# A change to a kernel

A Trainium2 kernel in Tile. Each change is traced through the code before it is run; then its result is given, and at the end why.

## The inputs

From the reference program:

~~~python
D_MODEL = 1024
BATCH = 1
SEQ = 1024
DEPTH = 1
CONV_CH = D_MODEL
CONV_WIDTH = 31
N_HEADS = 16
HEAD_DIM = 64
ATTN_DIM = N_HEADS * HEAD_DIM
DILATION_GROUPS = ((128, 1), (512, 4), (2048, 16))
ATTN_BLOCK = 128
D_FF = 2816
FFN_CONV_WIDTH = 3
EPS = 1e-6
SPLITS = (2 * CONV_CH, 2 * CONV_CH + ATTN_DIM, 2 * CONV_CH + 2 * ATTN_DIM, 2 * CONV_CH + 3 * ATTN_DIM)
IN_COLS = 2 * CONV_CH + 3 * ATTN_DIM + 2 * D_MODEL
kernel_name = "hybrid_conformer_conv_dilated_attn_block"
_drawn_inputs = setup_inputs
def setup_inputs(seed: int = 0) -> dict:
    key = jax.random.key(seed)
    ks = jax.random.split(key, 18)
    f32 = jnp.float32
    def nrm(k, shape, scale):
        return jax.random.normal(k, shape, f32) * scale
    return {
        'x': nrm(ks[0], (BATCH, SEQ, D_MODEL), 1.0),
        'norm1_g': 1.0 + nrm(ks[1], (DEPTH, D_MODEL), 0.1),
        'w_in': nrm(ks[2], (DEPTH, D_MODEL, IN_COLS), D_MODEL ** -0.5),
        'gate_b': nrm(ks[3], (DEPTH, 2 * D_MODEL), 0.02),
        'conv_w': nrm(ks[4], (DEPTH, CONV_WIDTH, CONV_CH), CONV_WIDTH ** -0.5),
        'conv_b': nrm(ks[5], (DEPTH, CONV_CH), 0.02),
        'conv_norm_g': 1.0 + nrm(ks[6], (DEPTH, CONV_CH), 0.1),
        'w_conv_out': nrm(ks[7], (DEPTH, CONV_CH, D_MODEL), CONV_CH ** -0.5),
        'q_norm_g': 1.0 + nrm(ks[8], (DEPTH, HEAD_DIM), 0.1),
        'k_norm_g': 1.0 + nrm(ks[9], (DEPTH, HEAD_DIM), 0.1),
        'w_attn_out': nrm(ks[10], (DEPTH, ATTN_DIM, D_MODEL), ATTN_DIM ** -0.5),
        'w_out': nrm(ks[11], (DEPTH, D_MODEL, D_MODEL), D_MODEL ** -0.5),
        'norm2_g': 1.0 + nrm(ks[12], (DEPTH, D_MODEL), 0.1),
        'w_up': nrm(ks[13], (DEPTH, D_MODEL, 2 * D_FF), D_MODEL ** -0.5),
        'ffn_conv_w': nrm(ks[14], (DEPTH, FFN_CONV_WIDTH, 2 * D_FF), FFN_CONV_WIDTH ** -0.5),
        'ffn_conv_b': nrm(ks[15], (DEPTH, 2 * D_FF), 0.02),
        'w_down': nrm(ks[16], (DEPTH, D_FF, D_MODEL), D_FF ** -0.5),
    }
def setup_inputs(seed=0):
    import zlib
    import numpy as np
    out = dict(_drawn_inputs(seed))
    spreads = {}
    factors = {'gate_b': 8.0, 'conv_b': 4.126, 'q_norm_g': 4.121, 'k_norm_g': 3.58, 'ffn_conv_b': 4.043}
    for name, (base, spread) in spreads.items():
        noise = np.random.default_rng([zlib.crc32(name.encode()), seed]).standard_normal(out[name].shape)
        drawn = base * np.exp(spread * noise) if base else spread * noise
        out[name] = __import__('jax').numpy.asarray(drawn.astype(out[name].dtype))
    for name, factor in factors.items():
        out[name] = (out[name] * factor).astype(out[name].dtype)
    return out
~~~

## The kernel

This version passes the check below. Parts that the changes do not touch are left out, as marked.

~~~python
from collections import deque
from contextlib import ExitStack
import numpy as np
import concourse.bass as bass
import concourse.bacc as bacc
import concourse.tile as tile
from concourse import mybir
from concourse.bass_utils import run_bass_kernel_spmd
from concourse.masks import make_identity
from concourse._compat import with_exitstack
F32 = mybir.dt.float32
F32R = mybir.dt.float32r
# ... lines 13 to 17 left out
P = 128
# ... lines 19 to 54 left out
GATES_AT = (2, 4)
# ... lines 56 to 70 left out
def block_kernel(ctx: ExitStack, tc: tile.TileContext, x, xT, x0, g2, pack, mask,
# ... lines 72 to 75 left out
    wp = ctx.enter_context(tc.tile_pool(name="wp", bufs=1))
# ... lines 77 to 99 left out
        hi = wp.tile([P, 1024], F32R, tag="whi", bufs=4, name=f"hi_{name}")[:, : src.shape[1]]
        lo = wp.tile([P, 1024], F32R, tag="wlo", bufs=4, name=f"lo_{name}")[:, : src.shape[1]]
        split(hi, lo, src)
        return hi, lo
    def wpiece(src, name, raw=None):
        raw = stage(src, name) if raw is None else raw
# ... lines 106 to 192 left out
            hi = wp.tile([P, 1024], F32R, tag="whi", bufs=4, name=f"hi_{name}")
            lo = wp.tile([P, 1024], F32R, tag="wlo", bufs=4, name=f"lo_{name}")
# ... lines 195 to 301 left out
    if True:
# ... lines 303 to 335 left out
        for tt in range(4, 8):
# ... lines 337 to 339 left out
        for tt in range(2):
# ... lines 341 to 372 left out
        def high(half, k, scale=None):
            kw = {} if scale is None else {"scale": scale}
# ... lines 375 to 389 left out
        wfirst = [[wp.tile([P, 1024], F32R, tag=t, bufs=4, name=f"{t}_gv{n}") for n in range(4)] for t in ("whi", "wlo")]
# ... lines 391 to 671 left out
        def sums(n):
            v, g = raws[n][0], raws[n][1]
            s = raws[n][2] = wp.tile([P, 1024], F32, tag="raw", bufs=4, name=f"gs_{n}")
            (v0, v1), (g0, g1), (s0, s1) = ((t[:, 0:512], t[:, 512:]) for t in (v, g, s))
            tt_(s0, g0, g1, add)
            tt_(s1, s0, v0, sub)
            tt_(g0, v0, g0, sub)
            tt_(v1, v1, s1, sub)
# ... lines 680 to 856 left out
        slots = [[wp.tile([P, 1024], F32R, tag=f"w{a}", bufs=4, name=f"qkv_{a}{i}") for a in ("hi", "lo")]
                 for i in range(4)]
        slots.append([p1a.tile([P, 1024], F32R, name=f"qkv_{a}4") for a in ("hi", "lo")])
# ... lines 860 to 898 left out
        def value_raw(chunk, half, to, at=(0, 1)):
# ... lines 900 to 1061 left out
    if True:
# ... lines 1063 to 1236 left out
        slots = [(h, half, n) for h in range(H) for half in range(2) for n in range(4)]
        pts = {}
        late, done = [], None
        for tag, n, dt, bufs in (("pf", 512, F32, 2), ("p7", 512, F32, 2), ("p6", 384, F32, 2), ("p45", 512, F32, 2),
                                 ("p3", 512, F32, 2), ("p2", 384, F32, 2), ("p1", 256, F32, 2), ("p0", 128, F32, 2),
                                 ("st", 8, F32, 4), ("ph", 512, F32R, 3), ("pl", 512, F32R, 3), ("ot", 512, F32, 2)):
            laid[tag] = ready2(tag, [P, n], dt, bufs, f"{tag}_first")
        ENG = mybir.EngineType
        with tc.manual_schedule(engines={ENG.Activation, ENG.DVE, ENG.PE, ENG.Pool}):
            apart = lambda at: at % 8 in APART or not 0 <= at < len(slots)
            pend, at_ = [], []
            tied.update((f"gt{c}", spilled[i]) for c, i in zip(LATE, BEHIND_SPILL))
            for i, number in GATE_PIECES:
                with tc.issue_after(v_highs[i].ins), tc.issue_after(v_lows[i].ins):
                    if not number:
                        fill(1)
                    for _ in range(number):
                        one_piece()
            for at in range(len(slots) + BACK + 1):
                count[2] += 1
                cur = slots[at] if at < len(slots) else None
                front, behind = (FRONT[at % 8], BEHIND[at % 8] + (START[at] if at < BACK else 0)) if cur else TAIL
                new = []
                if cur is not None:
                    h, half, n = cur
                    place = at % 8
                    if place == 4:
                        statistics(h)
                    if at == FIRST_VALUES:
                        with tc.issue_after(queued[0].ins):
                            values(0)
                    elif place == VALUES and h:
                        values(h)
                    if place == 1 and 0 < h < H - 1:
                        tiles[h + 1] = head(h + 1)
                    at_[:] = [at]
                    new = score(h, tiles[h], SCORES[half][n])
                for unit in late:
                    share(*unit)
                if len(pieces) > 2 and apart(at):
                    piece_high(2)
                fill(front)
                for n, soon in enumerate(COPIES):
                    if at == 0 or cur is not None and at > 1 and (at - soon) % 8 == 0 and at - soon < len(slots):
                        by_residue((at - soon) // 8 if at else 0, n)
                if at == BACK + 1:
                    compare(0)
                flips = []
                if BACK <= at < len(slots) + BACK:
                    fh, fhalf, fn = slots[at - BACK]
                    if FLIPS[fhalf][fn]:
                        flips.append(flip(fh, fhalf, FLIPS[fhalf][fn]))
                pend.append(flips)
                while len(pend) > (DEEP if at < len(slots) + NEAR_END else 1):
                    for w in pend.pop(0):
                        done = weigh(*w) or done
                late = []
                if done is not None:
                    result(*done)
                    done = None
                for ago, ready in ((BACK - 3, combine), (BACK - 4, compare)):
                    if BACK <= at - ago < len(slots) and slots[at - ago][1:] == (1, 0):
                        ready(slots[at - ago][0])
                if at == BACK + 1:
                    combine(0)
                for unit in new:
                    powers(*unit)
                if cur is not None and half == 0:
                    late = new
                for ago, n0, send in ((2, 0, far_out), (1, 3, near_to_far), (READ, 0, far_to_near)):
                    if 0 <= at - ago < len(slots) and slots[at - ago][1:] == (1, n0):
                        send(slots[at - ago][0])
                if at == len(slots):
                    p2_cm.__exit__(None, None, None)
                    keep_cm.__exit__(None, None, None)
                    hb2.append(ctx.enter_context(tc.tile_pool(name="hb2a", bufs=1, reuse_waits="tile")))
                    oT = [[hb2[0].tile([P, KT, 512], F32R, tag=f"hb{a}0", name=f"oT{a}0")] for a in range(2)]
                    heads = [o_fetch(0, k) for k in range(0, KT - 2, 2)]
                if at - len(slots) in (4, 5, 8, 9, 10, 11, 12):
                    o_step(heads if at - len(slots) != 9 else [])
                if at == len(slots) + BACK - 4:
                    heads.append(o_fetch(0, KT - 2))
                if at == len(slots) + BACK - 1:
                    ao_raws = [stage(w_ao[c], f"ao{c}") for c in range(2)]
                    for k in (0, 2):
                        o_raws[1, k] = o_raw(1, k)
# ... lines 1323 to 1329 stand in the diff
                if apart(at + 1):
                    piece_high(2)
            for _ in gates:
                piece_low()
                piece_high()
                o_step(heads)
    p2b_cm.__exit__(None, None, None)
    psH_cm.__exit__(None, None, None)
    hb2.append(ctx.enter_context(tc.tile_pool(name="hb2b", bufs=1, reuse_waits="tile")))
    def hb2_tile(shape, dt, tag, name):
        return hb2[int(tag[3])].tile(shape, dt, tag=tag, name=name)
    pR_cm = tc.tile_pool(name="ph3r", bufs=1, side="right", reuse_waits="tile")
    pR = pR_cm.__enter__()
    p3e_cm = tc.tile_pool(name="ph3e", bufs=1, reuse_waits="tile")
    p3e = p3e_cm.__enter__()
    sub, add = ALU.subtract, ALU.add
    tt_ = lambda o, a, b, op: dve.tensor_tensor(out=o, in0=a, in1=b, op=op)
    if True:
        for a in range(2):
            oT[a].append(hb2_tile([P, KT, 512], F32R, f"hb{a}1", f"oT{a}1"))
        with tc.issue_after(settled_o[3].ins):
            ao_first += [wpiece(w_ao[c], f"ao{c}", ao_raws[1] if c == 1 else None) for c in range(1, 4)]
        gated = {}
        r1, r2 = (pR.tile([P, 4, 512], F32, name=f"m_r{i}") for i in range(2))
        fs, fh = p3e.tile([P, 1024], F32, name="form_s"), p3e.tile([P, 1024], F32R, name="form_h")
        def gate_pair(c, half):
            cs = slice(half * 512, half * 512 + 512)
            gg = p3e.tile([P, 2, 512], F32, tag="e", bufs=3, name=f"gg_{c}_{half}")
            gb, ya = gated[c, half] = gg[:, 0], gg[:, 1]
            sp.dma_start(gb, dgate[8 + c][:, cs])
            gated["last"] = sp.dma_start(ya, dya[c][:, cs])
            with tc.issue_after((read_out[H - 1, 1] if c or half else highs[-2]).ins):
                act.activation(gb, gb, AF.Sigmoid, bias=pk[:, C_GB + 8 + c : C_GB + 9 + c])
        for k in range(0, KT, 2):
            if k == KT - 2:
                gate_pair(0, 0)
            later = [o_fetch(1, k)]
            for _ in range(3):
                o_step(later)
        tok = {n: hb1.tile([P, 2, 4, 512], F32R, tag=f"hb{t}", name=f"m_{n}")
               for n, t in (("a11", "00"), ("s3", "01"), ("a12", "10"), ("a22", "11"))}
        def halves(n, k, src):
            split(tok[n][:, 0, k], tok[n][:, 1, k], src)
        def merge(c, w, half):
            if (c, half) not in gated:
                gate_pair(c, half)
            gb, ya = gated.pop((c, half))
            yp = bank_ps(f"yb_{c}_{half}")
            for _ in gemm_half(yp, w, oT, half):
                pass
            k = c % 4
            a, b = r1[:, k], r2[:, k]
            tt_(gb, yp, gb, ALU.mult)
            if c < 4 and not half:
                tt_(b, ya, gb, add)
                halves("a11", k, b)
            elif c < 4:
                tt_(a, ya, gb, add)
                tt_(b, b, a, sub)
                halves("s3", k, b)
            elif half:
                tt_(ya, ya, gb, add)
                halves("a22", k, ya)
                tt_(a, a, ya, add)
                tt_(b, ya, b, sub)
            else:
                tt_(ya, ya, gb, add)
                halves("a12", k, ya)
                halves("s1", k, a)
                halves("s2", k, b)
                tt_(b, ya, b, sub)
        def forms_ahead(f, v, g, s, h):
            l, r = HALVES
            high = lambda o, a: act.activation(o, a, AF.Copy)
            low = lambda o, a, hi: tt_(o, a, hi.bitcast(F32), sub)
            def send(i, *ts):
                for j, t in enumerate(ts):
                    sp.dma_start(dform[f][i + j].bitcast(F32), t.bitcast(F32) if t is h else t)
            if f:
                high(h, v)
# ... lines 1410 to 1429 left out
            send(2, h, g)
            yield
            high(h[:, l], v[:, r])
            yield
            low(h[:, r], v[:, r], h[:, l])
            send(4, h)
        def wo_raw(k, j, i):
            return stage(w_o[j, :, 4 * k + 2 * i : 4 * k + 2 * i + 2, :].rearrange("p a b -> p (a b)"), f"wo{k}{j}_{i}")
        two = lambda t: t.rearrange("p (a b) -> p a b", a=2)
        def wo_split(src, name):
            return [two(t) for t in wsplit(src, name)]
        for half in range(2):
            for c in range(4):
                merge(c, ao_first[c], half)
        ws = [wpiece(w_ao[c], f"ao{c}") for c in range(4, 8)]
        raw = [stage(w_up[f], f"fv{f}") for f in (0, FT, 2)]
        for c in range(4, 8):
            merge(c, ws[c - 4], 1)
            if c == 5:
                for _ in forms_ahead(0, raw[0], raw[1], fs, fh):
                    pass
        for n in ("s1", "s2"):
            tok[n] = hb2_tile([P, 2, 4, 512], F32R, "hb01" if n == "s1" else "hb11", f"m_{n}")
        for _ in forms_ahead(2, raw[2], None, None, fh):
            pass
        b21 = [wo_raw(1, 0, i) for i in range(2)]
        b11 = [wo_raw(0, 0, i) for i in range(2)]
        wof = {n: [] for n in ("b11", "b21")}
        for c in range(4, 8):
            merge(c, ws[c - 4], 0)
            n, src = (("b11", b11), ("b21", b21))[c // 6]
            if c == 5:
                wof[n] = [wo_split(src[i], f"{n}_{i}") for i in range(2)]
        wof["b21"] = [wo_split(b21[i], f"b21_{i}") for i in range(2)]
        tok["s4"] = hb2_tile([P, 2, 4, 512], F32R, "hb10", "m_s4")
        p3e_cm.__exit__(None, None, None)
        p3_cm = tc.tile_pool(name="ph3", bufs=1, reuse_waits="tile")
        p3 = p3_cm.__enter__()
        psW_cm = tc.tile_pool(name="psW", bufs=1, space=PSUM, reuse_waits="tile")
        psW = psW_cm.__enter__()
        ss2 = p3.tile([P, 8, 2], F32, name="ss2")
        junk = p3.tile([P, 512], F32, name="junk")
        rows = {}
        def row(t, pl):
            rows[t] = pl.tile([P, 2, 512], F32, name=f"x2_{t}")
            for j in (0, 1):
                sp.dma_start(rows[t][:, j], x[t * P : (t + 1) * P, j * 512 : j * 512 + 512])
        for t in range(5):
            row(t, p3)
        banks_a = [psW.tile([P, 512], F32, name=f"wa_{t}") for t in range(4)]
        banks_b = {}
        def transpose_raw(src, tt):
            th, c0 = tt // 4, (tt % 4) * P
            wide = big_ps(f"tq_{tt}") if tt < 6 else None
            for kh in range(2):
                ps = bank_ps(f"tq_{tt}_{kh}") if wide is None else wide[:, kh * 512 : kh * 512 + 512]
                for j in range(4):
                    pe.transpose(ps[:, j * P : (j + 1) * P], src[kh][:, j * P : (j + 1) * P], ident)
                if wide is None:
                    act.activation(raws[th][:, kh, :, c0 : c0 + P], ps.rearrange("p (a b) -> p a b", a=4), AF.Copy)
            if wide is not None:
                act.activation(raws[th][:, :, :, c0 : c0 + P], wide.rearrange("p (k a b) -> p k a b", k=2, a=4), AF.Copy)
        def left_high(c, kh):
            q = cols[c]
            act.activation(lefts[kh][:, 0, :, q], raws[0][:, kh, :, q], AF.Copy)
        def left_low(c, kh):
            q = cols[c]
            tt_(lefts[kh][:, 1, :, q], raws[0][:, kh, :, q], lefts[kh][:, 0, :, q].bitcast(F32), sub)
        def block(o, n, t, w, start, stop):
            ts = slice(t % 4 * P, t % 4 * P + P)
            th, tl = tok[n][:, 0], tok[n][:, 1]
            for k in range(4):
                wh, wl = (v[:, k % 2] for v in wof[w][k // 2])
                pe.matmul(o, th[:, k, ts], wh, start=start and k == 0, stop=False, skip_group_check=not start)
                pe.matmul(o, th[:, k, ts], wl, start=False, stop=False, skip_group_check=not start)
                end = pe.matmul(o, tl[:, k, ts], wh, start=False, stop=stop and k == 3, skip_group_check=not start)
            return end
        def add_row(t, j, ps, spare=None):
            tt_(rows[t][:, j], ps, rows[t][:, j], add)
            if spare is not None:
# ... lines 1510 to 1516 stand in the diff
        def wo_scaled(tt, s1):
            r = rows[tt]
            z = cst.tile([P, 512], F32, tag="f2", bufs=2, name=f"z_{tt}")
            new = int(tt < 4)
            for j, o in ((1 - new, r[:, 1 - new]), (new, z)):
                dve.scalar_tensor_tensor(out=o, in0=r[:, j], scalar=s1[:, 1:2], in1=gb2[:, j * 512 : j * 512 + 512],
                                         op0=ALU.mult, op1=ALU.mult)
            return (r[:, 0], z) if new else (z, r[:, 1])
        def up_weights(f):
            v = stage(w_up[f], f"uv{f}")
            return v, wsplit(v, f"uv{f}")
        def up_half(o, w, i):
            product(o, four(w[0])[:, 4 * i : 4 * i + 4], four(w[1])[:, 4 * i : 4 * i + 4], *left[i], True)
        def up_first(f, w):
            xz = big_ps(f"xz_{f}")
            for i in range(2):
                up_half(xz[:, i * 512 : i * 512 + 512], w, i)
            return xz
        def up_sums(f, v):
            g = stage(w_up[FT + f], f"ug{f}")
            s = wp.tile([P, 1024], F32, tag="raw", bufs=4, name=f"s12_{f}")
            a11, a12, a21, a22 = v[:, 0:512], v[:, 512:], g[:, 0:512], g[:, 512:]
            s1, s2 = s[:, 0:512], s[:, 512:]
            dve.tensor_tensor(out=s1, in0=a21, in1=a22, op=ALU.add)
            dve.tensor_tensor(out=s2, in0=s1, in1=a11, op=ALU.subtract)
            sw = wsplit(s, f"s12_{f}")
            dve.tensor_tensor(out=a21, in0=a11, in1=a21, op=ALU.subtract)
            gw = wsplit(g, f"s3g_{f}")
            dve.tensor_tensor(out=a12, in0=a12, in1=s2, op=ALU.subtract)
            return [four(t) for t in sw], [four(t) for t in gw], a12
        def fetched(f, i, name):
            hi = wp.tile([P, 1024], F32R, tag="whi", bufs=4, name=f"hi_{name}{f}")
            lo = wp.tile([P, 1024], F32R, tag="wlo", bufs=4, name=f"lo_{name}{f}")
            fetch(hi, dform[f][i])
            fetch(lo, dform[f][i + 1])
            return hi, lo
        def fetched4(f):
            hi = wp.tile([P, 1024], F32R, tag="whi", bufs=4, name=f"hi_s4_{f}")[:, 0:512]
            lo = wp.tile([P, 1024], F32R, tag="wlo", bufs=4, name=f"lo_s4_{f}")[:, 0:512]
            fetch(hi, dform[f][4][:, 0:512])
            fetch(lo, dform[f][4][:, 512:])
            return hi, lo
        cols = (slice(0, 256), slice(256, 512))
        sub, add = ALU.subtract, ALU.add
        def high(n, src, q):
            act.activation(blocks[n][:, 0, :, q], src, AF.Copy)
        def low(n, src, q):
            dve.tensor_tensor(out=blocks[n][:, 1, :, q], in0=src, in1=blocks[n][:, 0, :, q].bitcast(F32), op=sub)
        ENG = mybir.EngineType
        with tc.manual_schedule(engines={ENG.Activation, ENG.DVE, ENG.PE}):
            wsum = hb2_tile([P, 4, 1024], F32, "hb00", "wsum")
            b12 = [wo_raw(0, 1, i) for i in range(2)]
            b22 = [wo_raw(1, 1, i) for i in range(2)]
            t1, t2 = [wsum[:, i] for i in range(2)], [wsum[:, 2 + i] for i in range(2)]
            half_w = {}
            def w_part(n, i, src):
                hi, lo = (wp.tile([P, 1024], F32R, tag=f"w{a}", bufs=4, name=f"{a}_{n}_{i}") for a in ("hi", "lo"))
                act.activation(hi, src, AF.Copy)
                tt_(lo, src, hi.bitcast(F32), sub)
                wof.setdefault(n, []).append([two(hi), two(lo)])
            def s4_part(i):
                q = slice(2 * i, 2 * i + 2)
                split(tok["s4"][:, 0, q], tok["s4"][:, 1, q], r2[:, q])
            for m in range(20):
                p, t = divmod(m, 4)
                if p == 0:
                    block(banks_a[t], "a11", t, "b11", True, True)
                elif p == 1:
                    banks_b[t] = bank_ps(f"wb_{t}")
                    block(banks_b[t], "a12", t, "b21", True, True)
                else:
                    block(banks_a[t], ("s2", "s1", "s4")[p - 2], t, ("t2", "t1", "b22")[p - 2], False, True)
                q, u = divmod(m - 1, 4)
                if q == 0:
                    add_row(u, 0, banks_a[u])
                elif q == 1:
                    add_row(u, 0, banks_b[u], banks_b[u])
                elif q == 2:
                    add_row(4 + u, 0, banks_a[u])
                elif q == 3:
                    add_row(4 + u, 1, banks_a[u])
                elif q == 4:
                    add_row(u, 1, banks_a[u], banks_a[u])
                if m == 0:
                    for i in range(2):
                        tt_(t1[i], b12[i], b11[i], sub)
                if m in (1, 2):
                    tt_(t2[m - 1], b22[m - 1], t1[m - 1], sub)
                if m in (4, 5):
                    w_part("t2", m - 4, t2[m - 4])
                    s4_part(m - 4)
                if m == 5:
                    pR_cm.__exit__(None, None, None)
                    p3x_cm = tc.tile_pool(name="ph3x", bufs=1, reuse_waits="tile")
                    p3x = p3x_cm.__enter__()
                    for t in range(5, 8):
                        row(t, p3x)
                    gb2 = p3x.tile([P, D], F32, name="gb2")
                    sp.dma_start(gb2, bass.AP(tensor=g2.tensor, offset=g2.offset, ap=[[0, P], [1, D]]))
                    room = hb1.tile([P, 4, 1024], F32R, tag="hb00", name="form1")
                    for i in range(2):
                        sp.dma_start(room[:, i].bitcast(F32), w_up[1 + i * FT])
                    ahead = forms_ahead(1, *(room[:, i].bitcast(F32) for i in range(3)), room[:, 3])
                if m in (8, 9):
                    w_part("t1", m - 8, t1[m - 8])
                if m in (12, 13):
                    w_part("b22", m - 12, b22[m - 12])
                if m in (11, 14):
                    i = int(m == 14)
                    tt_(t1[i], b22[i], b12[i], sub)
                if m in (16, 17):
                    w_part("t3", m - 16, t1[m - 16])
                if m == 14:
                    b21 = [wo_raw(1, 0, i) for i in range(2)]
                if m in (18, 19):
                    tt_(t2[m - 18], b21[m - 18], t2[m - 18], sub)
                if m in FORM_AT:
                    next(ahead, None)
                if m == 18:
                    rstds = [wo_rstd(0)]
                if m == 19:
                    rstds.append(wo_rstd(1))
                    scaled = [wo_scaled(0, rstds[0])]
            for _ in ahead:
                pass
            add_row(3, 1, banks_a[3], banks_a[3])
            psW_cm.__exit__(None, None, None)
            psA[0] = ctx.enter_context(tc.tile_pool(name="psA2", bufs=2, space=PSUM, reuse_waits="tile"))
            raws = [hb2_tile([P, 2, 4, 512], F32, tag=f"hb{1 - a}0", name=f"h2raw{a}") for a in range(2)]
            lefts = [hb2_tile([P, 2, 4, 512], F32R, tag=f"hb{a}1", name=f"h2left{a}") for a in range(2)]
            left = [(lefts[i][:, 0], lefts[i][:, 1]) for i in range(2)]
            def seven(t):
                banks_b[t] = bank_ps(f"wc_{t}")
                block(banks_b[t], "s3", t, "t3", True, True)
            def fourth(t):
                block(banks_b[t], "a22", t, "t4", False, True)
            seven(4)
            raw0 = stage(w_up[0], "uv0")
            w0 = hb1.tile([P, 4, 1024], F32R, tag="hb10", name="uv0")
            w0 = w0[:, 0], w0[:, 1]
# ... lines 1657 to 1674 stand in the diff
            add_row(6, 1, banks_b[6], junk)
            seven(7)
            add_row(4, 0, banks_b[4], banks_b[4])
            tt_(w0[1], raw0, w0[0].bitcast(F32), sub)
            transpose_raw(scaled[3], 3)
            rstds.append(wo_rstd(4))
            left_low(0, 0)
            fourth(5)
            left_high(1, 0)
            add_row(7, 1, banks_b[7], junk)
            left_high(1, 1)
            scaled.append(wo_scaled(4, rstds[4]))
            left_low(0, 1)
            left_low(1, 0)
            fourth(6)
            add_row(5, 0, banks_b[5], banks_b[5])
            left_low(1, 1)
            rstds.append(wo_rstd(5))
            fourth(7)
            transpose_raw(scaled[4], 4)
            add_row(6, 0, banks_b[6], banks_b[6])
            scaled.append(wo_scaled(5, rstds[5]))
            s6 = wo_rstd(6)
            add_row(7, 0, banks_b[7], banks_b[7])
            x6 = wo_scaled(6, s6)
            s7 = wo_rstd(7)
            xz0 = big_ps("xz_0")
            up_half(xz0[:, 0:512], w0, 0)
            transpose_raw(scaled[5], 5)
            up_half(xz0[:, 512:1024], w0, 1)
            w1 = fetched(1, 5, "uv")
            w2 = fetched(2, 5, "uv")
            forms0 = [[four(t) for t in fetched(0, i, n)] for i, n in ((0, "s12_"), (2, "s3g_"))]
            b11, b21 = raws[0][:, 0], raws[0][:, 1]
            b12, b22 = raws[1][:, 0], raws[1][:, 1]
            view = lambda t: t.rearrange("p (a b) -> p a b", a=4)
            tt_ = lambda o, a, b, op: dve.tensor_tensor(out=o, in0=a, in1=b, op=op)
            t1 = [view(wp.tile([P, 1024], F32, tag="raw", bufs=4, name=f"cb_t1_{i}")) for i in range(2)]
            xc = wp.tile([P, 1024], F32, tag="raw", bufs=4, name="xc")
            hb1_cm.__exit__(None, None, None)
            p4r_cm = tc.tile_pool(name="ph4r", bufs=1, side="right", reuse_waits="tile")
            p4r = p4r_cm.__enter__()
            t3 = [view(p4r.tile([P, 1024], F32, tag="st", bufs=2, name=f"cb_t3_{i}")) for i in range(2)]
            blocks = {n: p4r.tile([P, 2, 4, 512], F32R, name=f"blk_{n}") for n in ("t1", "t3", "t2")}
            q = cols[0]
            tt_(t1[0], b12[:, :, q], b11[:, :, q], sub)
            high("t1", t1[0], q)
            tt_(t3[0], b22[:, :, q], b12[:, :, q], sub)
            high("t3", t3[0], q)
            x7 = wo_scaled(7, s7)
            low("t1", t1[0], q)
            low("t3", t3[0], q)
            tt_(t3[0], t3[0], b11[:, :, q], add)
            transpose_raw(x6, 6)
            xz1 = big_ps("xz_1")
            up_half(xz1[:, 0:512], w1, 0)
            transpose_raw(x7, 7)
            up_half(xz1[:, 512:1024], w1, 1)
            high("t2", t3[0], q)
            act.activation(xc[:, 0:512], xz0[:, 0:512], AF.Copy)
            p3x_cm.__exit__(None, None, None)
            p3_cm.__exit__(None, None, None)
            p4_cm = tc.tile_pool(name="ph4", bufs=1, reuse_waits="tile")
            p4 = p4_cm.__enter__()
            for n in ("b22", "t4"):
                blocks[n] = p4.tile([P, 2, 4, 512], F32R, name=f"blk_{n}")
            blk = {n: (t[:, 0], t[:, 1]) for n, t in blocks.items()}
            xz2 = [bank_ps(f"xz_2{i}") for i in range(2)]
            for i in range(2):
                up_half(xz2[i], w2, i)
            q = cols[1]
            tt_(t3[1], b22[:, :, q], b12[:, :, q], sub)
            high("t3", t3[1], q)
            low("t2", t3[0], cols[0])
            low("t3", t3[1], q)
            tt_(t3[1], t3[1], b11[:, :, q], add)
            high("t2", t3[1], q)
            tt_(t1[1], b12[:, :, q], b11[:, :, q], sub)
            high("t1", t1[1], q)
            low("t2", t3[1], q)
# ... lines 1755 to 1785 left out
    if True:
# ... lines 1787 to 1824 left out
        def wload(k, j, fs, pl):
            raw = pl.tile([P, G * 512], F32, tag="raw" if pl is wp else "wr", bufs=4,
# ... lines 1827 to 1856 left out
    with tc.tile_pool(name="ph5", bufs=1, reuse_waits="tile") as p5_:
# ... lines 1858 to 1861 left out
        def gload(k, half, fs, dst=None):
            raw = dst if dst is not None else p5_.tile([P, G * 512], F32, tag="gr", bufs=4, name=f"gr{k}{half}_{fs[0]}")
# ... lines 1864 to 1872 left out
        def mac(banks, g, w, nf, start, stop, only=None, cols=slice(0, 512)):
            (gh, gl), (wh, wl) = g, w
            for n in range(4) if only is None else only:
# ... lines 1876 to 1882 left out
        tt = lambda o, a, b, op: dve.tensor_tensor(out=o, in0=a, in1=b, op=op)
# ... lines 1884 to 1891 left out
        for fs in groups:
            if fs not in groups[:2]:
                w = wload(0, 0, fs, wp)
            elif fs is groups[1]:
                rs11 = [residual(0, n, 0) for n in range(4)]
            with tc.issue_after((last_u if fs is groups[-2] else copied).ins) if fs in groups[2:] else ExitStack():
                g = early.pop(0) if early else gsplit(gload(0, 0, fs), f"b11_{fs[0]}")
                first2.append((g, rooms0 if fs is groups[0] else rooms if fs is groups[1] else wsplit(w, f"a11_{fs[0]}")))
            if fs is groups[1]:
# ... lines 1901 to 1908 left out
            elif fs is not groups[0]:
                mac(X, *first2[-1], len(fs), False, fs is groups[-1])
# ... lines 1911 to 1924 left out
        for fs in groups:
            s2, t2 = part("s2", fs), part("t2", fs)
            first, last = fs is groups[0], fs is groups[-1]
# ... lines 1928 to 1931 left out
            s1, t1 = wsplit(a21, f"s1_{fs[0]}"), gsplit(b12, f"t1_{fs[0]}")
            mac(Y, t1, s1, len(fs), first, last)
# ... lines 1934 to 1938 left out
        for fs in groups:
            s2, t2 = part("s2", fs), part("t2", fs)
            first, last = fs is groups[0], fs is groups[-1]
# ... lines 1942 to 1958 left out
        for fs in groups:
            s2, t2 = part("s2", fs), part("t2", fs)
            first, last = fs is groups[0], fs is groups[-1]
# ... lines 1962 to 1990 left out
        for banks, cols, queue in ((X, left, act), ([None] * 3 + [Y[0]], right, sp)):
            for i, (p2, p4, nf, last) in enumerate(ends):
                mac(banks, *p4, nf, i == 0 and cols is right, last, [3], cols)
# ... lines 1994 to 1996 left out
def _mask():
    def logs(dist, left=None):
        cnt = ((dist <= 128).astype(np.int64) + ((dist % 4 == 0) & (dist <= 512)) + (dist % 16 == 0)) * (dist >= 0)
        if left is not None:
# ... lines 2001 to 2051 left out
~~~

## The check

Each version is built for the chip and then run in the instruction-level simulator with its race detector on. The run must end, and the outputs must be finite and agree with the reference within bounds. A version can fail by a data race, a semaphore race, a deadlock, NaN or inf, wrong values, a read of memory that it has not written, or a refusal by the build. The simulator fills memory that was never written with NaN and refuses most reads of bytes that still belong to an earlier tile. Tile gives a tile its slot at its first write; tiles of one tag take their slots in the order in which the code first writes them, while other ready work may be reordered; a deadlock over slots is found when the kernel is built.

## Change 1, to the kernel above

~~~diff
--- before.py
+++ after.py
@@ -1323,7 +1323,7 @@
                     ao_first = [wpiece(w_ao[0], "ao0", ao_raws[0])]
                 if apart(at):
                     piece_low()
-                if at % 8 in GATES_AT or cur is None:
+                if at % 8 in GATES_AT and cur is not None:
                     gates_times()
                 with tc.issue_after(last_v.ins) if not at else ExitStack():
                     fill(behind)
@@ -1510,7 +1510,7 @@
                 sp.dma_start(dx2[t][:, j * 512 : j * 512 + 512], rows[t][:, j])
                 act.activation(spare, rows[t][:, j], AF.Square, accum_out=ss2[:, t, j : j + 1])
         def wo_rstd(tt):
-            s1 = p3.tile([P, 2], F32, tag="s1", bufs=2, name=f"s1_{tt}")
+            s1 = p3.tile([P, 2], F32, tag="s1", bufs=4, name=f"s1_{tt}")
             dve.tensor_tensor(out=s1[:, 0:1], in0=ss2[:, tt, 0:1], in1=ss2[:, tt, 1:2], op=ALU.add)
             rstd_of(s1[:, 1:2], s1[:, 0:1], D, s1[:, 0:1])
             return s1
@@ -1657,18 +1657,18 @@
             for i in range(2):
                 w_part("t4", i, t2[i])
             act.activation(w0[0], raw0, AF.Copy)
-            rstds.append(wo_rstd(2))
-            scaled.append(wo_scaled(1, rstds[1]))
             seven(5)
             transpose_raw(scaled[0], 0)
             add_row(4, 1, banks_b[4], junk)
+            rstds.append(wo_rstd(2))
             rstds.append(wo_rstd(3))
+            scaled.append(wo_scaled(1, rstds[1]))
+            seven(6)
+            add_row(5, 1, banks_b[5], junk)
             scaled.append(wo_scaled(2, rstds[2]))
-            seven(6)
+            fourth(4)
             transpose_raw(scaled[1], 1)
-            add_row(5, 1, banks_b[5], junk)
             scaled.append(wo_scaled(3, rstds[3]))
-            fourth(4)
             left_high(0, 0)
             left_high(0, 1)
             transpose_raw(scaled[2], 2)
~~~

### Trace

1. The hunks, in order.
 - Hunk 1 changes the condition on `gates_times()` from `at % 8 in GATES_AT or cur is None` to `at % 8 in GATES_AT and cur is not None`. It touches the work of `gates_times()` and its place in the queues.
 - Hunk 2 raises tag `s1` in `p3`, shape [P, 2] F32, from 2 to 4 buffers.
 - Hunk 3 reorders `wo_rstd`, `wo_scaled`, `seven`, `fourth`, `transpose_raw` and `add_row` for rows 1 to 6. It touches `ss2`, `z` (tag `f2`, bufs 2), the `wc_` banks, `raws[0]` and `junk`.

2. Hunk 1, trips. `cur = slots[at] if at < len(slots) else None`. With H = 16, `slots` holds 16·2·4 = 128 entries. For `at` = 0 to 127 both conditions agree: places 2 and 4 of each group of eight, 32 calls. From 128 on, the old version calls at every trip and the new one at none. The loop ends at 128 + BACK.

3. Are the skipped gates lost? After the loop stands `for _ in gates:` with `piece_low()`, `piece_high()` and `o_step(heads)`. It runs whatever the iterator still holds. If `gates_times` advances that same iterator, the work moves later and remains complete. Its body is left out. The reader of the result, `sp.dma_start(ya, dya[c][:, cs])`, comes after this drain in code, so Tile orders the DRAM read after the write.

4. Could extra drain trips break `o_step`? More trips would call `o_step(heads)`, possibly after `heads` is empty. The tail already passes an empty list at one trip (`heads if at - len(slots) != 9 else []`), so an empty list is an accepted argument, though whether work was in flight there is unseen.

5. Could pieces run ahead of gates and block a queue? `apart(at)` is true for every tail trip, so `piece_low()` and `piece_high(2)` keep being called. `whi` and `wlo` have four slots. If these calls took new slots without limit, ACT or DVE would wait on a gate matmul placed behind work that needs them, under the manual order. One call is guarded by `len(pieces) > 2`, but the filling of `pieces` and the two bodies are left out. The printed lines show no such cycle, and this stays the largest uncertainty.

6. Hunk 2. New order of sums: s1_0 and s1_1 at m = 18 and 19, then s1_2 and s1_3 before `wo_scaled(1, rstds[1])`. Live at that point are s1_1, s1_2 and s1_3. Two buffers would block s1_3 on s1_1, whose reader is later in DVE's order; four hold all. s1_4 takes the slot of s1_0, already read. Growth is two small slots.

7. Hunk 3, inputs of the sums. `wo_rstd(3)` reads both columns of `ss2[:, 3]`; column 1 comes from `add_row(3, 1, banks_a[3], banks_a[3])`, before `psW` closes. Row 2 finished within the loop. `rstds` is still filled 0, 1, 2, 3, so the indices match.

8. Does `f2` with two slots close a cycle? z_2 takes the slot of z_0, read by `transpose_raw(scaled[0], 0)`, earlier on PE. z_3 takes the slot of z_1, read by `transpose_raw(scaled[1], 1)`, now directly before `wo_scaled(3, ...)`. PE reaches that transpose after `seven(6)` and `fourth(4)`, neither needing z_3. z_4 follows the transpose of row 2. No cycle forms.

9. Is `fourth(4)` too early? It accumulates into `banks_b[4]` with `start=False`; the value after `seven(4)` must first be read by `add_row(4, 1, banks_b[4], junk)`. That line precedes it in code, so the write waits for the read. `add_row(4, 0, ...)` still follows. The Trainium skill's PSUM page says a matmul without the first flag adds where bits are set; this bank's bits were set by `seven(4)` alone, and `seven(5)` and `seven(6)` write other `wc_` tiles. The t4 parts were made above.

10. Is `raws[0]` complete for `left_high(0, 0)`? It reads columns 0 to 255, written by transposes 0 and 1. Both stand above it. `left_high(1, ...)` still follows transpose 3. `add_row(5, 1, ..., junk)` follows `seven(5)`; `junk` is rewritten by ACT only, in order.

11. Weighing. Hunks 2 and 3 agree with each other and close on printed lines. Hunk 1 postpones work; the possible fault is a queue deadlock over slots in unseen helpers. The riskiest new placement is that of the gate work from the tail on, with `for _ in gates:` behind it. A pass is forecast.

Verdict before the run: it passes the check (chance of passing: 72 in 100).

### Result

The version passed the check.

## Why change 1 passed

A near version deadlocked:

~~~text
DeadlockException: Deadlock detected!
Tile hi_uv1_10483 (needed by I-10485, InstDMACopy from kernel.py::146) is waiting for a slot of tag 'whi' of pool 'wp' (bufs=4); all of that tag's slots are held by hi_t3_0_10132, hi_t3_1_10153, hi_t4_0_10227, hi_t4_1_10231.
Tile lo_uv1_10484 (needed by I-10486, InstDMACopy from kernel.py::146) is waiting for a slot of tag 'wlo' of pool 'wp' (bufs=4); all of that tag's slots are held by lo_t3_0_10133, lo_t3_1_10154, lo_t4_0_10228, lo_t4_1_10232.
Tile s1_3_10266 (needed by I-10267, InstTensorTensor from kernel.py::1514) is waiting for a slot of tag 's1' of pool 'ph3' (bufs=2); all of that tag's slots are held by s1_1_10193, s1_2_10236.
[cut]
~~~

From that version to this one:

~~~diff
--- before.py
+++ after.py
@@ -1511,5 +1511,5 @@
                 act.activation(spare, rows[t][:, j], AF.Square, accum_out=ss2[:, t, j : j + 1])
         def wo_rstd(tt):
-            s1 = p3.tile([P, 2], F32, tag="s1", bufs=2, name=f"s1_{tt}")
+            s1 = p3.tile([P, 2], F32, tag="s1", bufs=4, name=f"s1_{tt}")
             dve.tensor_tensor(out=s1[:, 0:1], in0=ss2[:, tt, 0:1], in1=ss2[:, tt, 1:2], op=ALU.add)
             rstd_of(s1[:, 1:2], s1[:, 0:1], D, s1[:, 0:1])
@@ -1658,8 +1658,8 @@
                 w_part("t4", i, t2[i])
             act.activation(w0[0], raw0, AF.Copy)
-            rstds.append(wo_rstd(2))
             seven(5)
             transpose_raw(scaled[0], 0)
             add_row(4, 1, banks_b[4], junk)
+            rstds.append(wo_rstd(2))
             rstds.append(wo_rstd(3))
             scaled.append(wo_scaled(1, rstds[1]))
~~~

The place most easily broken is the run of `s1` tiles. `rstds.append(wo_rstd(2))` and `rstds.append(wo_rstd(3))` now both stand before `scaled.append(wo_scaled(1, rstds[1]))`, the reader of s1_1. On DVE's fixed order three tiles, s1_1, s1_2 and s1_3, are therefore live at once. The line that holds them is `tag="s1", bufs=4`.

The near version had `bufs=2` with the same order of `wo_rstd(3)` before `wo_scaled(1, ...)`. Its message says so: s1_3, needed by I-10267, an InstTensorTensor, waits while s1_1_10193 and s1_2_10236 hold both slots. The release of s1_1 needs `wo_scaled(1, ...)`, which stands behind that very instruction on DVE. The `whi` and `wlo` waits of uv1, held by the t3 and t4 pieces, are likely consequences: `fourth` and `seven` wait behind the stuck queue.

The other differing line, `wo_rstd(2)` placed before `seven(5)` or after `add_row(4, 1, ...)`, leaves s1_2 ahead of s1_3 either way, so the buffer count decides; that split was not run. The rule, that a tile waits for a slot while earlier tiles hold them all, comes from the message and the slot rule of the check.

On a chip. No chip run of this version is shown, and a pass in the simulator leaves that open.

The trace in hindsight. The forecast was right, and step 6 decided it: "Two buffers would block s1_3 on s1_1, whose reader is later in DVE's order; four hold all." The near version's message names exactly these tiles.



The counts hold: 128 slots, 32 gate calls, s1_4 in the slot of s1_0.

Steps 3, 4 and 5 rested on left-out bodies: `gates_times`, `o_step`, `piece_low` and `piece_high`. The pass settles for this build that leaving out the tail's calls of `gates_times()` closes no slot cycle and loses no value the check sees. Step 11 ranked that gate move as the riskiest placement; the printed evidence points to the `s1` slots.

To carry over. When a reorder puts several producers of one tag before the first one's reader on an engine with a fixed order, count the tiles live at once and compare with that tag's `bufs`.
